# A change to a kernel

A Trainium2 kernel in raw Bass. Each change is traced through the code before it is run; then its result is given, and at the end why.

## The inputs

From the reference program:

~~~python
D_MODEL = 1024
BATCH = 1
SEQ = 256
DEPTH = 1
D_MIX = D_MODEL
D_POOL = D_MIX // 2
D_ATTN = D_MIX - D_POOL
POOL_WINDOWS = (2, 4, 8, 16)
N_POOL_GROUPS = len(POOL_WINDOWS)
POOL_GROUP_DIM = D_POOL // N_POOL_GROUPS
HEAD_DIM = 64
N_HEADS = D_ATTN // HEAD_DIM
DILATION_PAIRS = ((128, 1), (512, 4), (2048, 16))
Q_BLOCK = 128
D_PROJ_IN = D_POOL + 3 * D_ATTN
D_FF = 2816
N_MOD = 9
EPS = 1e-6
DEPTH_2 = 2
N_MIXERS = 2
N_HEADS_2 = D_MODEL // HEAD_DIM
MIX_WIDTH = N_HEADS_2 * HEAD_DIM
N_KV_A = max(1, N_HEADS_2 // 8)
N_KV_B = max(1, N_HEADS_2 // 4)
WINDOW = 128
MOBA_BLOCK = 256
MOBA_TOPK = 3
MOBA_Q_CHUNK = 16
ROPE_THETA = 10000.0
NORM_EPS = 1e-5
NEG = -1e30
N_LAYERS_A = (DEPTH_2 + 1) // 2
N_LAYERS_B = DEPTH_2 // 2
IN_A = 2 * MIX_WIDTH + 2 * N_KV_A * HEAD_DIM
IN_B = 2 * MIX_WIDTH + 2 * N_KV_B * HEAD_DIM
_drawn_inputs = setup_inputs
def setup_inputs(seed=0):
    out = dict(first_inputs(seed))
    for name, value in second_inputs(seed + 1).items():
        if name != "x":
            out[name + "_2"] = value
    return out
def setup_inputs(seed=0):
    import zlib
    import numpy as np
    out = dict(_drawn_inputs(seed))
    spreads = {}
    factors = {'b_ada': 2.69,
     'g_ffn1': 7.367,
     'g_mix': 4.872,
     'pool_scale': 5.284,
     'g_ffn2': 7.279,
     'norm_g_2': 8.0,
     'sinks_a_2': 5.317,
     'final_g_2': 2.943}
    for name, (base, spread) in spreads.items():
        noise = np.random.default_rng([zlib.crc32(name.encode()), seed]).standard_normal(out[name].shape)
        drawn = base * np.exp(spread * noise) if base else spread * noise
        out[name] = jnp.asarray(drawn.astype(out[name].dtype))
    for name, factor in factors.items():
        out[name] = (out[name] * factor).astype(out[name].dtype)
    return out
~~~

## The kernel

This version passes the check below. Parts that the changes do not touch are left out, as marked.

~~~python
from contextlib import ExitStack
import numpy as np
import concourse.bass as bass
from concourse import mybir
F32 = mybir.dt.float32
F32R = mybir.dt.float32r
ALU = mybir.AluOpType
ACT = mybir.ActivationFunctionType
AX_X = mybir.AxisListType.X
P = 128
S = 256
D = 1024
DC = D // P
F = 2816
UC = 256
UNIT = DC * UC
FB = F // UC
# ... lines 18 to 21 left out
SCALE = HD ** -0.5
MOD_UNITS = 9 * D // UC
MOD_START = 2 * D // UC
SW = 384
C_IDENT, C_ROT, C_DIST, C_MULT, C_WIN, C_CAUSAL = 0, 128, 256, 640, 1024, 1408
# ... lines 27 to 49 left out
        out[:, C_COUNT + 16 * g:C_COUNT + 16 * (g + 1)] = w / np.minimum(np.arange(16) + 1, w)
    return out
# ... lines 52 to 65 stand in the diff
            for i in range(1, 4):
                order += [f"Q{i}", f"TPV{i - 1}", "ROTQ", f"Z{i}", f"SC{i}"]
            order += ["OUTA", "TPV3", "OUTB", "OUT1", "OUT2", "OUT3"]
        for what in order:
# ... lines 70 to 72 left out
            if kind in ("U", "K", "V", "KV", "Q", "Z", "W"):
                st.update(job=True, p=p, first=p == first_job)
# ... lines 75 to 82 left out
                    u += 1
            elif kind in ("ROTK", "ROTQ"):
# ... lines 85 to 92 stand in the diff
                y += 2
            elif kind in ("OUTA", "OUTB", "OUT"):
                st["u"] = u
                st["first_y"] = first_y
                if kind != "OUTA":
# ... lines 98 to 101 left out
        for st, after in zip(steps, steps[1:]):
            st["next"] = after
        if name == "pool":
            u += 3 * FB
        plans[name] = steps
# ... lines 107 to 112 stand in the diff
def build(nc, x, c, w_ada, b_ada, g_ffn1, w1_gate, w1_up, w1_down, g_mix, w_in, w_pool, pool_scale, w_out,
          g_ffn2, w2_gate, w2_up, w2_down, g_final, norm_g_2, w_in_a_2, sinks_a_2, w_in_b_2, w_out_2,
          final_g_2, shape_consts, out):
    with ExitStack() as ctx:
        def sb(name, shape, dt=F32):
            return ctx.enter_context(nc.sbuf_tensor(name, shape, dt))
        def sem(name):
            return ctx.enter_context(nc.semaphore(name))
# ... lines 121 to 123 left out
        ada = sb("ada", [P, 2, DC, UC])
        macc = sb("macc", [P, 2, UC])
# ... lines 126 to 150 left out
        ones = sb("ones", [P, P])
# ... lines 152 to 155 left out
        cT = sb("cT", [P, DC])
# ... lines 157 to 170 left out
        acc = [ctx.enter_context(nc.psum_tensor(f"acc{i}", [P, 512], F32)) for i in range(4)]
        sc = [ctx.enter_context(nc.psum_tensor(f"sc{i}", [P, 512], F32)) for i in range(2)]
        tp0 = ctx.enter_context(nc.psum_tensor("tp0", [P, 512], F32))
        stat = ctx.enter_context(nc.psum_tensor("stat", [P, 512], F32))
# ... lines 175 to 178 left out
        mod0_ps, mod1_ps, mod2_ps = sc[1][:, 0:16], stat[:, S:S + 4], sc[0][:, 0:4]
        rope_c, rope_s = tn[:, 0:2], tn[:, 2:4]
        rowsA = kd[0:72, 0, 0:P]
        rowsB = kd[0:60, 1, 0:P]
# ... lines 183 to 190 left out
        c_mul = cT[:, :].unsqueeze(2).to_broadcast([P, DC, UC])
# ... lines 192 to 199 left out
        rows_in = sem("rows_in")
        x_in = sem("x_in")
        ada0_in = [sem(f"ada0_in{s}") for s in range(5)]
        ada_in = [sem(f"ada_in{s}") for s in range(2)]
        set_done = sem("set_done")
        rows_t = sem("rows_t")
        gains_done = sem("gains_done")
# ... lines 207 to 212 stand in the diff
        res_done = sem("res_done")
        sq_done = sem("sq_done")
# ... lines 215 to 233 left out
        sm_read = sem("sm_read")
# ... lines 235 to 259 left out
        w_ada_v = by_chunk(w_ada[0])
# ... lines 261 to 271 left out
        def head_place(mixer, local):
            kv = {"pool": local // 2, "window": local // 8, "causal": local // 4}[mixer]
            v = {"pool": local, "window": local // 8, "causal": local // 4}[mixer]
            return local % 2, kv, HD * v
        @block.sync
        def _(sp):
            def load_unit(u, view, add=0, reps=None):
                if u >= NS or reps is not None:
# ... lines 280 to 330 stand in the diff
                            continue
                        n = st["i"] if st["kind"] != "OUTB" else 0
                        if st["kind"] in ("OUTB", "OUT"):
                            load_unit(st["u"], out_w[name][:, :, n * UC:(n + 1) * UC])
                        else:
# ... lines 336 to 342 stand in the diff
                    sp.dma_start(sinks[:, :], sinks_a_2.to_broadcast([P, 16])).then_inc(late_in, 16)
            for j in range(4):
                sp.wait_ge(res_out, j + 1)
                sp.dma_start(out[0].rearrange("(b p) n -> p b n", p=P)[:, :, j * UC:(j + 1) * UC],
                             xo[:, :, j * UC:(j + 1) * UC]).then_inc(out_sent, 16)
            sp.wait_ge(out_sent, 64)
        @block.gpsimd
        def _(pool):
            steps = [0]
            def link(ins):
                steps[0] += 1
# ... lines 354 to 371 stand in the diff
                slope = 2.0 ** (-8.0 * (h + 1) / 8)
                link(nc.gpsimd.tensor_scalar(alibi[:, h % 2], consts[:, C_DIST:C_DIST + SW], -slope, None, ALU.mult))
                nc.gpsimd.tensor_tensor(alibi[:, h % 2], alibi[:, h % 2], consts[:, C_MULT:C_MULT + SW],
                                        ALU.add).then_inc(alibi_done, 1)
            def pooling(g):
                src = tmp[:, g]
                own = tmp[:, g, 8:8 + S]
                for i in range(g + 1):
                    to = pw[:, i % 2]
                    link(nc.gpsimd.tensor_tensor(to[:, 8:8 + S], src[:, 8:8 + S], src[:, 8 - 2 ** i:8 - 2 ** i + S],
                                                 ALU.add))
                    src = to
                win = src[:, 8:8 + S]
                link(nc.gpsimd.tensor_scalar(win, win, 1.0 / 2 ** (g + 1), None, ALU.mult))
                link(nc.gpsimd.tensor_tensor(win[:, 0:16], win[:, 0:16],
                                             consts[:, C_COUNT + 16 * g:C_COUNT + 16 * (g + 1)], ALU.mult))
                ins = nc.gpsimd.tensor_tensor(own, win, own, ALU.subtract)
                ins.then_inc(pooled, 1)
                pool.wait_ge(pooled, g + 1)
            pool.wait_ge(tables_in, 16)
            bias(0)
            bias(1)
            pool.wait_ge(hlo_done, FB)
            link(nc.gpsimd.memset(tmp[:, :, 0:8], 0.0))
            for st in PLANS["pool"]:
                if st["kind"] == "U":
                    pool.wait_ge(job_out, st["p"] + 1)
                    pooling(2 * st["i"])
                    pooling(2 * st["i"] + 1)
# ... lines 401 to 410 stand in the diff
                if u >= UNITS:
                    return
                n = 16 * (u // NS + 1)
                act.wait_ge(landed[u % NS], n + 16 * reps if reps is not None else n)
                nc.scalar.activation(whi[:, u % NS], raw[:, u % NS], ACT.Copy).then_inc(hi_done, 1)
# ... lines 416 to 423 left out
            def deviation(k):
                act.wait_ge(ss_done, DC * (k + 1))
                eps = tiny[:, 0:1] if k <= 3 else tiny[:, 1:2]
                nc.scalar.activation(std[:, :], ss_ps, ACT.Sqrt, bias=eps, scale=1.0 / D).then_inc(std_done, 1)
            def norm_high(k):
                for m in range(DC):
# ... lines 430 to 435 stand in the diff
                pair = bank[:, :].rearrange("p (b n) -> p b n", b=2)
                kind, i, mixer = st["kind"], st["i"], st["mixer"]
                if kind == "U":
                    ins = nc.scalar.activation(tmp[:, 2 * i:2 * i + 2, 8:8 + S], pair, ACT.Copy)
                elif kind == "K":
                    to = kd[:, 2 * i:2 * i + 2] if mixer == "pool" else kraw[:, :, :]
                    ins = nc.scalar.activation(to, pair, ACT.Copy)
                elif kind == "V":
                    ins = nc.scalar.activation(vv[:, :, UC * i:UC * (i + 1)], pair, ACT.Copy)
                elif kind == "KV":
# ... lines 446 to 448 left out
                elif kind == "Q":
                    ins = nc.scalar.activation(qT[:, :, :] if mixer == "pool" else qraw[:, :, :], pair, ACT.Copy,
                                               scale=SCALE)
# ... lines 452 to 455 left out
                else:
                    if i:
                        act.wait_ge(ylo_done, st["y"])
                    for n in range(2):
                        ch = 48 + 2 * i + n
# ... lines 461 to 464 left out
                if kind == "W":
                    act.wait_ge(job_out, st["p"] + 1)
                    nc.scalar.activation(yhi[:, 2 * i:2 * i + 2], kraw[:, :, :], ACT.Copy).then_inc(yhi_done, 1)
                else:
                    high(st["u"] + NS)
            def duplicate(st):
                act.wait_ge(rope_done, st["r"] + 1)
                for half in range(2):
                    for src in range(2):
                        if st["mixer"] == "window":
                            to, of = kd[64 * half:64 * half + 64, src], kraw[64 * src:64 * src + 64, 0]
                        else:
                            to, of = kd[64 * half:64 * half + 64, src::2], kraw[64 * src:64 * src + 64, :]
# ... lines 478 to 491 left out
            def probabilities(st, n):
                h = st["h"] + n
                act.wait_ge(tp_done, h + 1)
                nc.scalar.activation(probT[:, h % 2], tp[h % 2][:, 0:SW], ACT.Copy).then_inc(pt_done, 1)
            def outputs(st, early):
# ... lines 497 to 499 left out
                for n in range(2):
# ... lines 501 to 503 left out
                    nc.scalar.activation(yhi[:, y_chunk(st, n)], og[:, g % 2], ACT.Copy).then_inc(yhi_done, 1)
            def mixer(name):
                before = None
                for st in PLANS[name]:
# ... lines 508 to 523 left out
                    elif st["kind"] in ("OUTB", "OUT"):
# ... lines 525 to 527 left out
                        else:
                            k = MIX_NORM[name] + 1
                            act.wait_ge(delta, DC * RESIDUAL[k] + 2 * j + 2)
                            if j == 0:
# ... lines 532 to 537 stand in the diff
                done = (FB * 3 - 1) * f
                def silu(i, reps=None):
                    add = reps if reps is not None else 0
                    if n0 + i > 0:
                        act.wait_ge(hid_done, n0 + i + add)
                    nc.scalar.activation(silu_g, sc[0][:, :].rearrange("p (b n) -> p b n", b=2),
                                         ACT.Silu).then_inc(silu_done, 1)
                def hidden_high(i, reps=None):
                    act.wait_ge(hid_done, n0 + i + 1 + (reps if reps is not None else 0))
                    nc.scalar.activation(hhi[:, :, :], hidden, ACT.Copy).then_inc(hhi_done, 1)
# ... lines 548 to 553 left out
                with act.Fori(0, FB - 1) as j:
                    u = base + 2
# ... lines 556 to 561 left out
                    hidden_high(1, reps=j)
                    high(u + 5, reps=j)
# ... lines 564 to 580 stand in the diff
            high(2)
            ffn(0)
# ... lines 583 to 605 left out
            nc.scalar.activation(fst[:, 1], fst[:, 0], ACT.Sqrt, bias=tiny[:, 1:2], scale=1.0 / D).then_inc(fstd_done, 1)
        @block.vector
        def _(dve):
# ... lines 609 to 613 left out
            def low(u, reps=None):
                if u >= UNITS:
                    return
                dve.wait_ge(hi_done, u + 1 + (3 * reps if reps is not None else 0))
                nc.vector.tensor_tensor(wlo[:, u % NS], raw[:, u % NS], whi[:, u % NS].bitcast(F32),
                                        ALU.subtract).then_inc(lo_done, 1)
            def residual(k, chunks=range(DC)):
                for m in chunks:
# ... lines 622 to 626 left out
                    else:
                        gate = mod[:, 40 + m:41 + m] if k == 2 else gate_h[:, k // 2, m:m + 1]
# ... lines 629 to 631 left out
            def normalise(k):
                dve.wait_ge(std_done, k + 1)
                link(nc.vector.reciprocal(rstd[:, :], std[:, :]))
                for m in range(DC + 1):
                    if m < DC:
                        if k == 3:
                            nc.vector.scalar_tensor_tensor(out=hT[:, m], in0=hT[:, m], scalar=norm_gain(k, m),
                                                           in1=rstd[:, :], op0=ALU.mult,
                                                           op1=ALU.mult).then_inc(res_done, 1)
# ... lines 641 to 643 left out
                        nc.vector.scalar_tensor_tensor(out=tn[:, m % 4], in0=hT[:, m], scalar=norm_gain(k, m),
                                                       in1=rstd[:, :], op0=ALU.mult, op1=ALU.mult).then_inc(t_done, 1)
                    if m > 0 and k != 3:
                        n = m - 1
                        dve.wait_ge(nhi_done, DC * tnum[k] + n + 1)
                        nc.vector.scalar_tensor_tensor(out=nlo[:, n], in0=tn[:, n % 4], scalar=norm_shift(k, n),
# ... lines 650 to 666 stand in the diff
                return nc.vector.scalar_tensor_tensor(
                    out=coefA[:, k], in0=mod[:, 24 * k + 8:24 * k + 16], scalar=1.0,
                    in1=gainT[:, gain_col[k]:gain_col[k] + 8], op0=ALU.add, op1=ALU.mult)
            def job(st):
# ... lines 671 to 675 left out
                elif st["kind"] == "Q" and st["next"]["kind"] in ("TPV", "ROTK") or st["kind"] == "Z":
# ... lines 677 to 679 left out
            def rope(st):
# ... lines 681 to 684 left out
                if one:
                    src, ps = kraw[:, 0], rot_ps[:, 0:S]
                    a, b, to, co, si = rope_c[:, 0], rope_s[:, 0], kraw[:, 0], cos1, sin1
                else:
                    src = kraw[:, :, :] if st["kind"] == "ROTK" else qraw[:, :, :]
                    ps = rot_ps[:, :].rearrange("p (b n) -> p b n", b=2)
                    a, b, co, si = rope_c, rope_s, cos2, sin2
                    to = kraw[:, :, :] if st["kind"] == "ROTK" else qT[:, :, :]
                nc.vector.tensor_tensor(a, src, co, ALU.mult).then_inc(dve_step, 1)
# ... lines 694 to 696 left out
                nc.vector.tensor_tensor(to, a, b, ALU.add).then_inc(rope_done, 1)
            def masked_max(st, n):
# ... lines 699 to 704 left out
                else:
                    at = C_WIN if st["mixer"] == "window" else C_CAUSAL
# ... lines 707 to 711 left out
                ins.then_inc(sm_read, 1)
                dve.wait_ge(sm_read, h + 1)
                if st["mixer"] == "window":
                    head = st["local"] + n
                    nc.vector.tensor_scalar(nm[:, s], mx[:, s], sinks[:, head:head + 1], -1.0, ALU.max,
                                            ALU.mult).then_inc(nm_done, 1)
                else:
                    nc.vector.tensor_scalar(nm[:, s], mx[:, s], -1.0, None, ALU.mult).then_inc(nm_done, 1)
# ... lines 720 to 730 left out
            def outputs(st):
                for n in range(2):
# ... lines 733 to 742 left out
                    ch = y_chunk(st, n)
# ... lines 744 to 746 left out
            def mixer(name):
                before, query = None, None
                for st in PLANS[name]:
# ... lines 750 to 771 left out
                    elif kind == "TPV":
# ... lines 773 to 775 left out
                    elif kind in ("OUTB", "OUT"):
                        if name != "causal":
                            residual(MIX_NORM[name] + 1, range(2 * st["i"], 2 * st["i"] + 2))
# ... lines 779 to 784 stand in the diff
            def gate(st):
                dve.wait_ge(job_out, st["p"] + 1)
                pair = acc[st["p"] % 2][:, :].rearrange("p (b n) -> p b n", b=2)
                nc.vector.scalar_tensor_tensor(out=sz[:, :, :], in0=sz[:, :, :], scalar=1.0, in1=pair, op0=ALU.add,
                                               op1=ALU.mult).then_inc(z_done, 1)
            def ffn(f):
                base, n0 = FFN_UNIT[f], FB * f
                done = (FB * 3 - 1) * f
                up_ps = sc[1][:, :].rearrange("p (b n) -> p b n", b=2)
                def hidden_product(i, reps=None):
                    add = reps if reps is not None else 0
                    dve.wait_ge(silu_done, n0 + i + 1 + add)
                    if n0 + i > 0:
                        dve.wait_ge(hlo_done, n0 + i + add)
                    nc.vector.tensor_tensor(hidden, silu_g, up_ps, ALU.mult).then_inc(hid_done, 1)
                def hidden_low(i, reps=None):
                    dve.wait_ge(hhi_done, n0 + i + 1 + (reps if reps is not None else 0))
                    nc.vector.tensor_tensor(hlo[:, :, :], hidden, hhi[:, :, :].bitcast(F32),
                                            ALU.subtract).then_inc(hlo_done, 1)
                low(base + 3)
                dve.wait_ge(ffn_used, done + 2)
# ... lines 806 to 813 stand in the diff
                    dve.wait_ge(ffn_used, 3 * j + (done + 4))
                    hidden_product(1, reps=j)
                    low(u + 4, reps=j)
# ... lines 817 to 831 stand in the diff
                low(base + 3 * FB + 2)
            nc.vector.memset(tiny[:, 0:1], EPS1)
# ... lines 834 to 837 left out
            nc.vector.tensor_copy(gainT[:, :], sc[0][:, 128:188]).then_inc(gains_done, 1)
            dve.wait_ge(c_done, 1)
# ... lines 840 to 845 stand in the diff
            link(coefficient(0))
# ... lines 847 to 853 left out
            dve.wait_ge(mod_done, 32)
# ... lines 855 to 864 left out
            nc.vector.tensor_reduce(fst[:, 0], fss[:, :, :], AX_X, ALU.add).then_inc(fsum_done, 1)
# ... lines 866 to 874 left out
        def _(pe):
            mm = nc.tensor.matmul
            def split_product(to, stat_hi, stat_lo, mov_hi, mov_lo, first, last):
                mm(to, stat_hi, mov_hi, start=first, stop=False, skip_group_check=True)
                mm(to, stat_hi, mov_lo, start=False, stop=False, skip_group_check=True)
                return mm(to, stat_lo, mov_hi, start=False, stop=last, skip_group_check=True)
            def sum_squares(k, m):
# ... lines 882 to 890 stand in the diff
                hi, lo = rows8(whi, slot), rows8(wlo, slot)
                order = [(m, ch) for m in chunks for ch in range(DC)]
                if k is not None:
                    order = [(m, ch) for ch in range(DC) for m in chunks]
                for m, ch in order:
                    if k is not None and m == 0:
                        pe.wait_ge(nlo_done, DC * tnum[k] + ch + 1)
                    at = slice(m * P, (m + 1) * P)
                    ins = split_product(bank[:, m * S:(m + 1) * S], hi[:, ch, at], lo[:, ch, at],
                                        nhi[:, ch], nlo[:, ch], ch == 0 and (k is None or m == 0), ch == DC - 1)
                return ins
            def project_rows(bank, slot, col, width, at0):
                hi, lo = rows8(whi, slot), rows8(wlo, slot)
                for b in range(2):
                    for ch in range(DC):
                        tok = slice(b * P, (b + 1) * P)
                        to = bank[:, at0 + b * width:at0 + (b + 1) * width]
# ... lines 908 to 948 left out
            def rotate(st):
# ... lines 950 to 954 left out
                if st["kind"] == "ROTK" and st["mixer"] == "window":
                    mm(rot_ps[:, 0:S], rotation, kraw[:, 0], start=True, stop=True).then_inc(rot_done, 1)
                else:
                    src = kraw if st["kind"] == "ROTK" else qraw
                    mm(rot_ps[:, :], rotation, src[:, :, :].rearrange("p b n -> p (b n)"), start=True,
                       stop=True).then_inc(rot_done, 1)
# ... lines 961 to 967 stand in the diff
                for n in heads:
                    h = st["h"] + n
                    half, kv, _ = head_place(st["mixer"], st["local"] + n)
                    if h >= 2:
                        pe.wait_ge(sm_read, h - 1)
                    part = slice(64 * half, 64 * half + 64)
                    mm(sc[h % 2][:, 0:P], qT[part, n // 2, 0:P], kd[part, kv, 0:P], start=True, stop=True)
                    mm(sc[h % 2][:, P:SW], qT[part, n // 2, P:S], kd[part, kv, :], start=True,
# ... lines 976 to 984 left out
            def values(st, n):
                h, g = st["h"] + n, st["g"] + n // 2
                half, _, col = head_place(st["mixer"], st["local"] + n)
# ... lines 988 to 991 left out
                to = o_ps[n // 2]
# ... lines 993 to 1008 left out
            def y_ready(st, ch):
                pe.wait_ge(ylo_done, st["first_y"] + (ch // 2 + 1 if ch < 4 else ch - 1)
                           if st["mixer"] == "pool" else st["first_y"] + ch + 1)
            def out_product(st, j, m, chunks, first, last):
                hi, lo = rows8(whi, st["u"] % NS), rows8(wlo, st["u"] % NS)
                at = slice(m * P, (m + 1) * P)
# ... lines 1015 to 1020 left out
            def out_rows(st, j, b, chunks, last):
                hi, lo = rows8(whi, st["u"] % NS), rows8(wlo, st["u"] % NS)
                tok = slice(b * P, (b + 1) * P)
                to = acc[j][:, b * S:(b + 1) * S]
# ... lines 1025 to 1032 left out
            def residual_rows(j):
                for b in range(2):
                    for n in range(2):
                        at = b * S + n * P
# ... lines 1037 to 1079 left out
            def mixer(name):
                before = None
                for st in PLANS[name]:
# ... lines 1083 to 1085 left out
                    elif kind in ("ROTK", "ROTQ"):
                        rotate(st)
                    elif kind == "SC":
                        scores(st, (2, 3) if before["kind"] == "Z" else range(4))
                    elif kind == "TPV":
                        attend(st, before["kind"] == "Q")
# ... lines 1092 to 1097 stand in the diff
            def ffn(f):
                base, n0, k = FFN_UNIT[f], FB * f, FFN_NORM[f]
                def gate(u, i, reps=None, norm=None):
                    add = reps if reps is not None else 0
                    pe.wait_ge(lo_done, u + 1 + 3 * add)
                    if n0 + i > 0:
                        pe.wait_ge(silu_done, n0 + i + add)
                    project(sc[0], u % NS, norm).then_inc(ffn_used, 1)
                def up(u, i, reps=None):
                    add = reps if reps is not None else 0
                    pe.wait_ge(lo_done, u + 1 + 3 * add)
                    if n0 + i > 0:
                        pe.wait_ge(hid_done, n0 + i + add)
                    project(sc[1], u % NS).then_inc(ffn_used, 1)
                def down(u, i, reps=None):
                    add = reps if reps is not None else 0
                    hi, lo = rows2(whi, u % NS), rows2(wlo, u % NS)
                    pe.wait_ge(lo_done, u + 1 + 3 * add)
                    pe.wait_ge(hlo_done, n0 + i + 1 + add)
                    for m in range(DC):
                        for n in range(2):
                            at = slice(m * P, (m + 1) * P)
                            ins = split_product(acc[m // 2][:, (m % 2) * S:(m % 2 + 1) * S], hi[:, n, at], lo[:, n, at],
                                                hhi[:, n], hlo[:, n], False, False)
                        yield m, ins
                gate(base, 0, norm=k)
# ... lines 1124 to 1129 stand in the diff
                    for m, ins in down(base + 4, 0, reps=j):
# ... lines 1131 to 1143 stand in the diff
                sum_squares(k + 1, DC - 2)
                sum_squares(k + 1, DC - 1)
            pe.wait_ge(consts_in, 16)
            pe.wait_ge(rows_in, 128)
            nc.tensor.transpose(sc[0][:, 0:72], rowsA, ident[0:72, 0:72]).then_inc(rows_t, 1)
            nc.tensor.transpose(sc[0][:, 128:188], rowsB, ident[0:60, 0:60]).then_inc(rows_t, 1)
            pe.wait_ge(x_in, 16)
            for m in range(DC):
                for b in range(2):
                    at = (m % 2) * S + b * P
# ... lines 1154 to 1168 stand in the diff
            pe.wait_ge(tables_in, 16)
            mixer("pool")
# ... lines 1171 to 1186 left out
        for st in PLANS[name]:
# ... lines 1188 to 1210 left out
~~~

## The check

Each version is built for the chip and then run in the instruction-level simulator with its race detector on. The run must end, and the outputs must be finite and agree with the reference within bounds. A version can fail by a data race, a semaphore race, a deadlock, NaN or inf, wrong values, a read of memory that it has not written, or a refusal by the build. The simulator fills memory that was never written with NaN and refuses most reads of bytes that still belong to an earlier tile.

## Change 1, to the kernel above

~~~diff
--- before.py
+++ after.py
@@ -52,14 +52,16 @@
 MIX_NORM = {"pool": 1, "window": 4, "causal": 5}
 def mixer_plan():
     u, p, r, h, g, y, z = 3 * FB, 0, 0, 0, 0, 0, 0
+    mods = MOD_START
     plans = {}
     for name in ("pool", "window", "causal"):
         steps = []
         first_job, first_head, first_pair, first_y, first_rot = p, h, g, y, r
         if name == "pool":
-            order = ["U0", "U1", "MOD28", "K0", "K1", "V0", "V1", "Q0", "SC0",
-                     "W0", "W1", "MAC30", "MAC31", "Q1", "TPV0", "SC1",
-                     "OUTA", "TPV1", "OUTB", "MOD30", "MAC32", "MAC33", "OUT1", "OUT2", "MOD32", "OUT3"]
+            order = ["U0", "U1", "K0", "MAC20", "K1", "V0", "MOD20", "V1", "MAC22", "Q0", "SC0",
+                     "W0", "W1", "MOD22", "MAC24", "Q1", "TPV0", "SC1",
+                     "OUTA", "TPV1", "OUTB", "MOD24", "MAC26", "OUT1", "MOD26", "MAC28", "OUT2",
+                     "MOD28", "MAC30", "OUT3", "MOD30"]
         else:
             order = ["KV0", "Q0"] if name == "window" else ["K0", "V0", "Q0"]
             order += ["ROTK", "ROTQ", "Z0", "SC0"]
@@ -85,8 +87,11 @@
                 st.update(r=r, p=p - 1 if kind == "ROTQ" else first_job)
                 r += 1
             elif kind == "SC":
-                st.update(h=h, local=h - first_head, rots=r)
+                st.update(h=h, local=h - first_head, rots=r, mods=mods)
                 h += 4
+            elif kind == "MOD":
+                st["h"] = h
+                mods = i + 2
             elif kind == "TPV":
                 st.update(h=first_head + 4 * i, g=g, y=y, local=4 * i)
                 g += 2
@@ -107,6 +112,15 @@
     assert u == 3 * FB + 12 + 3 * FB + 13 + 14
     return plans, u
 PLANS, UNITS = mixer_plan()
+ADA_SLOT = {a: 1 if 9 <= a < 20 else a % 2 for a in range(MOD_START, MOD_UNITS)}
+def ada_landings(a):
+    return 16 * sum(ADA_SLOT[n] == ADA_SLOT[a] for n in range(MOD_START, a + 1))
+def by_act(a):
+    return a % 3 != 2 if a < MOD_START else 20 <= a < 32 and a % 2 == 1
+def products(a, act):
+    return sum(by_act(n) == act for n in range(a + 1))
+def slot_before(a):
+    return max([n for n in range(MOD_START, a) if ADA_SLOT[n] == ADA_SLOT[a]], default=-1) + 1
 FFN_UNIT = (0, 3 * FB + 12)
 FFN_NORM = (0, 2)
 RESIDUAL = {1: 0, 2: 1, 3: 2, 5: 3}
@@ -207,6 +221,7 @@
         c_done = sem("c_done")
         x_t = sem("x_t")
         prod_done = sem("prod_done")
+        aprod_done = sem("aprod_done")
         macc_done = sem("macc_done")
         mod_cols = sem("mod_cols")
         mod_done = sem("mod_done")
@@ -280,51 +295,63 @@
                     sp.wait_ge(lo_done, u - NS + 1 + (3 * reps if reps is not None else 0))
                 sp.dma_start(raw[:, u % NS, :].rearrange("p (c n) -> p c n", c=view.shape[1]),
                              view).then_inc(landed[u % NS], 16)
-            def load_ada(a, col, reps=None):
-                if a >= 10 or reps is not None:
-                    sp.wait_ge(macc_done, a - 9 + (2 * reps if reps is not None else 0))
-                sp.dma_start(ada[:, a % 2], w_ada_v[:, :, bass.ds(col, UC)]).then_inc(ada_in[a % 2], 16)
+            def load_ada(a, reps=None):
+                col = a * UC if reps is None else reps * UC + a * UC
+                if slot_before(a):
+                    sp.wait_ge(macc_done, slot_before(a) + (reps if reps is not None else 0))
+                sp.dma_start(ada[:, ADA_SLOT[a]], w_ada_v[:, :, bass.ds(col, UC)]).then_inc(ada_in[ADA_SLOT[a]], 16)
+            sp.dma_start(rowsB[52:60, :], c.rearrange("a (k p) -> (a k) p", p=P)).then_inc(rows_in, 16)
+            sp.dma_start(rowsB[0:8, :], g_ffn1.rearrange("a (k p) -> (a k) p", p=P)).then_inc(rows_in, 16)
             sp.dma_start(consts[:, 0:P], shape_consts[:, 0:P]).then_inc(consts_in, 16)
             sp.dma_start(rowsA, b_ada.rearrange("a (k p) -> (a k) p", p=P)).then_inc(rows_in, 16)
             sp.dma_start(xo[:, :, :], x[0].rearrange("(b p) n -> p b n", p=P)).then_inc(x_in, 16)
             for a in range(MOD_START):
                 if a >= 5:
-                    sp.wait_ge(mod_cols, a - 4)
+                    sp.wait_ge(macc_done, a - 4)
                 sp.dma_start(start_slots[a % 5], w_ada_v[:, :, a * UC:(a + 1) * UC]).then_inc(ada0_in[a % 5], 16)
-                if a == 5:
-                    sp.wait_ge(mod_cols, 4)
+                if a == 6:
+                    sp.wait_ge(macc_done, 4)
                     load_unit(0, ffn_w[0][0][:, :, 0:UC])
-            sp.wait_ge(mod_cols, 5)
+            sp.wait_ge(macc_done, 5)
             load_unit(1, ffn_w[0][1][:, :, 0:UC])
-            sp.wait_ge(mod_cols, MOD_START)
+            sp.wait_ge(macc_done, 6)
+            load_ada(8)
+            sp.wait_ge(macc_done, MOD_START)
             for f in range(2):
                 base = FFN_UNIT[f]
                 gate, up, down = ffn_w[f]
                 if f == 1:
                     load_unit(base, gate[:, :, 0:UC])
                     load_unit(base + 1, up[:, :, 0:UC])
+                    load_ada(32)
+                    load_ada(33)
                 first = f == 0
                 if first:
                     sp.dma_start(rows8(raw, 2), gate[:, :, UC:2 * UC]).then_inc(landed[2], 16)
+                    load_ada(9)
                     load_unit(3, up[:, :, UC:2 * UC])
                     load_unit(4, down[:, 0:2, :])
-                    load_ada(8, 8 * UC)
-                    load_ada(9, 9 * UC)
                     sp.dma_start(consts[:, P:C_END], shape_consts[:, P:C_END]).then_inc(tables_in, 16)
-                with sp.Fori(1 if first else 0, FB - 1) as j:
-                    u = base + 2
-                    load_unit(u, gate[:, :, bass.ds(j * UC + UC, UC)], reps=j)
-                    load_unit(u + 1, up[:, :, bass.ds(j * UC + UC, UC)], reps=j)
-                    load_unit(u + 2, down[:, bass.ds(j * 2, 2), :], reps=j)
-                    if first:
-                        load_ada(8, j * 2 * UC + 8 * UC, reps=j)
-                        load_ada(9, j * 2 * UC + 9 * UC, reps=j)
+                for start, end in ((1, FB - 1),) if first else ((0, 2), (2, FB - 1)):
+                    with sp.Fori(start, end) as j:
+                        u = base + 2
+                        load_unit(u, gate[:, :, bass.ds(j * UC + UC, UC)], reps=j)
+                        load_unit(u + 1, up[:, :, bass.ds(j * UC + UC, UC)], reps=j)
+                        load_unit(u + 2, down[:, bass.ds(j * 2, 2), :], reps=j)
+                        if first:
+                            load_ada(10, reps=j - 1)
+                    if end == 2:
+                        load_ada(34)
+                        load_ada(35)
+                if first:
+                    load_ada(19)
                 load_unit(base + 32, down[:, 2 * (FB - 1):2 * FB, :])
                 if first:
-                    load_ada(28, 28 * UC)
-                    load_ada(29, 29 * UC)
+                    load_ada(20)
+                    load_ada(21)
                     sp.dma_start(wpool[:, :, :], w_pool[0].rearrange("g c d -> c g d")).then_inc(wpool_in, 16)
-                    ada_after = {3 * FB + 2: (30, 31), 3 * FB + 9: (32, 33), 3 * FB + 11: (34, 35)}
+                    ada_after = {3 * FB + 5: (22, 23), 3 * FB + 8: (24, 25), 3 * FB + 9: (26, 27),
+                                 3 * FB + 10: (28, 29), 3 * FB + 11: (30, 31)}
                 for name in ("pool",) if first else ("window", "causal"):
                     for st in PLANS[name]:
                         if "u" not in st or st["kind"] == "OUTA":
@@ -336,7 +363,7 @@
                             at = first_col[name][st["kind"]] + n * UC
                             load_unit(st["u"], in_w[name][:, :, at:at + UC])
                         for a in ada_after.get(st["u"], ()):
-                            load_ada(a, a * UC)
+                            load_ada(a)
                 if first:
                     sp.dma_start(fgain[:, :], final_g_2.rearrange("(a n) -> a n", a=1).to_broadcast([P, D])
                                  ).then_inc(late_in, 16)
@@ -354,18 +381,23 @@
                 ins.then_inc(pool_step, 1)
                 pool.wait_ge(pool_step, steps[0])
             def product(a, reps=None):
-                n = 16 * ((a - MOD_START) // 2 + 1)
-                pool.wait_ge(ada_in[a % 2], n + 16 * reps if reps is not None else n)
-                nc.gpsimd.tensor_tensor(ada[:, a % 2], ada[:, a % 2], c_mul, ALU.mult).then_inc(prod_done, 1)
+                to = ada[:, ADA_SLOT[a]]
+                pool.wait_ge(ada_in[ADA_SLOT[a]], ada_landings(a) + (16 * reps if reps is not None else 0))
+                nc.gpsimd.tensor_tensor(to, to, c_mul, ALU.mult).then_inc(prod_done, 1)
             nc.gpsimd.memset(ones[:, :], 1.0).then_inc(set_done, 1)
             nc.gpsimd.memset(zero_r[:, :].bitcast(F32), 0.0).then_inc(set_done, 1)
             nc.gpsimd.memset(pw[:, :, :], 0.0).then_inc(set_done, 1)
             pool.wait_ge(c_done, 1)
+            for a in range(MOD_START):
+                if not by_act(a):
+                    pool.wait_ge(ada0_in[a % 5], 16 * (a // 5 + 1))
+                    nc.gpsimd.tensor_tensor(start_slots[a % 5], start_slots[a % 5], c_mul,
+                                            ALU.mult).then_inc(prod_done, 1)
             product(8)
             product(9)
             with pool.Fori(0, FB - 1) as j:
                 product(10, reps=j)
-                product(11, reps=j)
+            product(20)
             def bias(h):
                 if h >= 2:
                     pool.wait_ge(sm_read, h - 1)
@@ -401,10 +433,10 @@
                 elif st["kind"] == "SC":
                     for h in range(max(2, 4 * st["i"]), 4 * st["i"] + 4):
                         bias(h)
-                elif st["kind"] == "MAC":
+                elif st["kind"] == "MAC" and st["i"] > 20:
                     product(st["i"])
-            product(34)
-            product(35)
+            for a in range(32, MOD_UNITS):
+                product(a)
         @block.scalar
         def _(act):
             def high(u, reps=None, by=None):
@@ -430,6 +462,16 @@
                     act.wait_ge(t_done, DC * tnum[k] + m + 1)
                     nc.scalar.activation(nhi[:, m], tn[:, m % 4], ACT.Identity,
                                          bias=norm_shift(k, m)).then_inc(nhi_done, 1)
+            def product(a):
+                if a < MOD_START:
+                    to = start_slots[a % 5]
+                    act.wait_ge(ada0_in[a % 5], 16 * (a // 5 + 1))
+                else:
+                    to = ada[:, ADA_SLOT[a]]
+                    act.wait_ge(ada_in[ADA_SLOT[a]], ada_landings(a))
+                for ch in range(DC):
+                    ins = nc.scalar.activation(to[:, ch], to[:, ch], ACT.Copy, scale=cT[:, ch:ch + 1])
+                ins.then_inc(aprod_done, 1)
             def job(st):
                 act.wait_ge(job_done, st["p"] + 1)
                 bank = acc[st["p"] % 2]
@@ -532,6 +574,8 @@
                                 load_sqrt(k)
                             squares(k, range(2 * j, 2 * j + 2))
                         high(st["u"] + NS)
+                    elif st["kind"] == "MAC":
+                        product(st["i"] + 1)
                     before = st
             def ffn(f):
                 base, n0 = FFN_UNIT[f], FB * f
@@ -564,17 +608,23 @@
                 load_sqrt(FFN_NORM[f] + 1)
                 squares(FFN_NORM[f] + 1)
                 high(base + 3 * FB + 2)
-            act.dma_start(rowsB[52:60, :], c.rearrange("a (k p) -> (a k) p", p=P)).then_inc(rows_in, 16)
-            for at, g in ((0, g_ffn1), (8, g_mix), (16, g_ffn2), (32, norm_g_2), (48, pool_scale)):
+            for at, g in ((8, g_mix), (16, g_ffn2), (32, norm_g_2), (48, pool_scale)):
                 rows = g.rearrange("a (k p) -> (a k) p", p=P)
                 act.dma_start(rowsB[at:at + rows.shape[0], :], rows).then_inc(rows_in, 16)
             act.dma_start(rowsB[24:32, :], g_final.rearrange("(k p) -> k p", p=P)).then_inc(rows_in, 16)
             act.wait_ge(gains_done, 2)
             nc.scalar.activation(cT[:, :], gainT[:, 52:60], ACT.Silu).then_inc(c_done, 1)
             act.wait_ge(set_done, 4)
+            act.wait_ge(c_done, 1)
             load_sqrt(0)
+            product(0)
+            product(1)
             squares(0)
+            product(3)
             deviation(0)
+            product(4)
+            product(6)
+            product(7)
             high(0)
             norm_high(0)
             high(1)
@@ -650,17 +700,20 @@
                                                        in1=nhi[:, n].bitcast(F32), op0=ALU.add,
                                                        op1=ALU.subtract).then_inc(nlo_done, 1)
             def reduce_products(a, reps=None):
-                n = a - MOD_START + 1
-                dve.wait_ge(prod_done, n + (2 * reps if reps is not None else 0))
-                dve.wait_ge(mod_cols, a - 1 + (2 * reps if reps is not None else 0))
-                nc.vector.tensor_reduce(macc[:, a % 2], ada[:, a % 2].rearrange("p c n -> p n c"), AX_X,
+                add = reps if reps is not None else 0
+                dve.wait_ge(aprod_done if by_act(a) else prod_done, products(a, by_act(a)) + add)
+                slot = a % 2 if a < MOD_START else ADA_SLOT[a]
+                last = max([n for n in range(a) if (n % 2 if n < MOD_START else ADA_SLOT[n]) == slot], default=-1)
+                if last >= 0:
+                    dve.wait_ge(mod_cols, last + 1 + add)
+                src = start_slots[a % 5] if a < MOD_START else ada[:, slot]
+                nc.vector.tensor_reduce(macc[:, slot], src.rearrange("p c n -> p n c"), AX_X,
                                         ALU.add).then_inc(macc_done, 1)
             def mod_out(a, count=2, reps=None):
                 n = 2 * count
-                add = 2 * reps if reps is not None else 0
-                dve.wait_ge(mod_cols, a + count + add)
-                ps = mod0_ps if a == 0 else mod2_ps if 28 <= a < 34 else mod1_ps
-                at = 2 * a if reps is None else reps * 4 + 2 * a
+                dve.wait_ge(mod_cols, a + count + (reps if reps is not None else 0))
+                ps = mod0_ps if a == 0 else (mod2_ps if 20 <= a < 32 or a == 34 else mod1_ps)[:, 0:n]
+                at = 2 * a if reps is None else reps * 2 + 2 * a
                 nc.vector.tensor_tensor(mod[:, bass.ds(at, n)], ps, biasT[:, bass.ds(at, n)],
                                         ALU.add).then_inc(mod_done, count)
             def coefficient(k):
@@ -779,6 +832,7 @@
                         low(st["u"] + NS)
                     elif kind == "MAC":
                         reduce_products(st["i"])
+                        reduce_products(st["i"] + 1)
                     elif kind == "MOD":
                         mod_out(st["i"])
                     before = st
@@ -806,8 +860,14 @@
                 hidden_product(0)
                 low(base + 4)
                 hidden_low(0)
-                reduce_products(34 if f else 8)
-                reduce_products(35 if f else 9)
+                if f == 0:
+                    reduce_products(8)
+                    reduce_products(9)
+                    mod_out(8, 1)
+                else:
+                    reduce_products(32)
+                    reduce_products(33)
+                    mod_out(32)
                 with dve.Fori(0, FB - 1) as j:
                     u = base + 2
                     low(u + 3, reps=j)
@@ -817,15 +877,17 @@
                     hidden_low(1, reps=j)
                     low(u + 5, reps=j)
                     if f == 0:
-                        mod_out(8, reps=j)
+                        mod_out(9, 1, reps=j)
                         reduce_products(10, reps=j)
-                        reduce_products(11, reps=j)
                 if f == 1:
+                    reduce_products(34)
+                    reduce_products(35)
                     mod_out(34)
                     dve.wait_ge(mod_done, MOD_UNITS)
                     link(nc.vector.tensor_scalar(gate_h[:, 1], mod[:, 64:72], 0.5, None, ALU.mult))
                 else:
-                    dve.wait_ge(mod_done, 28)
+                    mod_out(19, 1)
+                    dve.wait_ge(mod_done, 20)
                     nc.vector.tensor_scalar(gate_h[:, 0], mod[:, 16:24], 0.5, None, ALU.mult)
                     link(coefficient(1))
                 residual(FFN_NORM[f] + 1)
@@ -840,6 +902,8 @@
             for m in range(DC):
                 dve.wait_ge(x_t, 2 * (m // 2) + 2)
                 nc.vector.tensor_copy(hT[:, m], acc[m // 2][:, (m % 2) * S:(m % 2 + 1) * S]).then_inc(res_done, 1)
+            for a in range(MOD_START):
+                reduce_products(a)
             low(0)
             mod_out(0, MOD_START)
             dve.wait_ge(mod_done, MOD_START)
@@ -882,9 +946,10 @@
                 pe.wait_ge(sq_done, DC * k + m + 1)
                 mm(ss_ps, ones[:, :], sq[:, m % 4], start=(m == 0), stop=(m == DC - 1)).then_inc(ss_done, 1)
             def mod_sum(a, to, reps=None):
-                pe.wait_ge(macc_done, a - MOD_START + 1 + (2 * reps if reps is not None else 0))
+                pe.wait_ge(macc_done, a + 1 + (reps if reps is not None else 0))
+                slot = a % 2 if a < MOD_START else ADA_SLOT[a]
                 for n in range(2):
-                    ins = mm(to[:, n:n + 1], macc[:, a % 2, n * P:(n + 1) * P], ones[:, 0:1],
+                    ins = mm(to[:, n:n + 1], macc[:, slot, n * P:(n + 1) * P], ones[:, 0:1],
                              start=True, stop=True)
                 ins.then_inc(mod_cols, 1)
             def project(bank, slot, k=None, chunks=(0, 1)):
@@ -961,7 +1026,7 @@
             def scores(st, heads):
                 if st["mixer"] == "pool":
                     pe.wait_ge(job_out, st["jobs"])
-                    pe.wait_ge(mod_done, 30)
+                    pe.wait_ge(mod_done, st["mods"])
                 else:
                     pe.wait_ge(rope_done, st["rots"])
                     pe.wait_ge(kd_done, 1 if st["mixer"] == "window" else 2)
@@ -1092,6 +1157,8 @@
                     elif kind in ("OUTA", "OUTB", "OUT"):
                         out_step(st)
                     elif kind == "MOD":
+                        if st["h"]:
+                            pe.wait_ge(sm_read, st["h"])
                         mod_sum(st["i"], mod2_ps[:, 0:2])
                         mod_sum(st["i"] + 1, mod2_ps[:, 2:4])
                     before = st
@@ -1124,6 +1191,11 @@
                 up(base + 1, 0)
                 for bank in acc:
                     mm(bank[:, :], zero_r[:, 0:P], zero_r[:, :], start=True, stop=False, skip_group_check=True)
+                if f == 0:
+                    mod_sum(8, mod1_ps[:, 0:2])
+                else:
+                    mod_sum(32, mod1_ps[:, 0:2])
+                    mod_sum(33, mod1_ps[:, 2:4])
                 with pe.Fori(0, FB - 1) as j:
                     gate(base + 2, 1, reps=j)
                     up(base + 3, 1, reps=j)
@@ -1131,13 +1203,16 @@
                         if m == DC - 1:
                             ins.then_inc(ffn_used, 1)
                     if f == 0:
-                        mod_sum(8, mod1_ps[:, 0:2], reps=j)
-                        mod_sum(9, mod1_ps[:, 2:4], reps=j)
-                if f == 1:
-                    mod_sum(34, mod1_ps[:, 0:2])
-                    mod_sum(35, mod1_ps[:, 2:4])
+                        pe.wait_ge(mod_done, 9 + j)
+                        mod_sum(9, mod1_ps[:, 0:2], reps=j)
+                if f == 0:
+                    pe.wait_ge(mod_done, 19)
+                    mod_sum(19, mod1_ps[:, 0:2])
                 for m, ins in down(base + 32, FB - 1):
                     ins.then_inc(delta, 1)
+                    if f == 1 and m == 1:
+                        mod_sum(34, mod2_ps[:, 0:2])
+                        mod_sum(35, mod2_ps[:, 2:4])
                     if m >= 3 and m % 2:
                         sum_squares(k + 1, m - 3)
                         sum_squares(k + 1, m - 2)
@@ -1154,15 +1229,9 @@
                     ins = nc.tensor.transpose(acc[m // 2][:, at:at + P], xo[:, b, m * P:(m + 1) * P], ident)
                 ins.then_inc(x_t, 1)
             pe.wait_ge(set_done, 4)
-            pe.wait_ge(c_done, 1)
             for a in range(MOD_START):
-                pe.wait_ge(ada0_in[a % 5], 16 * (a // 5 + 1))
-                for n in range(2):
-                    for ch in range(DC):
-                        ins = mm(mod0_ps[:, 2 * a + n:2 * a + n + 1], start_slots[a % 5][:, ch, n * P:(n + 1) * P],
-                                 cT[:, ch:ch + 1], start=(ch == 0), stop=(ch == DC - 1))
-                ins.then_inc(mod_cols, 1)
-                if a == 3:
+                mod_sum(a, mod0_ps[:, 2 * a:2 * a + 2])
+                if a == 1:
                     for m in range(DC):
                         sum_squares(0, m)
             ffn(0)
~~~

### Trace

Step 1. Hunks in order.
- Plan: the pool mixer's `order` moves MAC/MOD steps, one MAC now covering two units. SC steps gain `mods`, MOD steps gain `h`.
- Helpers: `ADA_SLOT`, `ada_landings`, `by_act`, `products`, `slot_before`.
- New semaphore `aprod_done`.
- SP: c and g_ffn1 rows move here; start loads wait on `macc_done`; `load_ada` uses slots; the loop is split for f == 1; `ada_after` gets new keys.
- Pool: products for 2, 5, 8 to 20, even 22 to 30, and 32 to 35.
- ACT: `product(a)` over ada or start slots, at start-up and at MAC steps.
- DVE: `reduce_products` and `mod_out` re-indexed, with calls at start, in both ffns, and two per MAC.
- PE: `mod_sum` takes `macc` and ones for all units. The PSUM outputs are sc[1] 0:16, stat S:S+4 and sc[0] 0:4. `scores` waits `mods`; MOD waits `sm_read`.

Step 2. Constants. MOD_START = 8, MOD_UNITS = 36, FB = 11. NS is not printed, but a loop of three units per trip uses a fixed `u % NS` while `landed` rises by 16 per trip, so NS = 3. `rows_in` still reaches 128: three DMAs on SP (c, g_ffn1, rowsA) and five on ACT make eight.

Step 3. Start-up. ACT forms 0, 1, 3, 4, 6, 7 and Pool forms 2, 5. DVE `reduce_products(3)` waits aprod 3 and mod_cols 2. PE gives mod_cols 2 before its sum_squares block. ACT `squares(0)` lies between product(1) and product(3), and PE reaches sum_squares after `a == 1`, so neither blocks the other. SP loads 5, 6 and 7 at macc 1, 2 and 3. The wait for macc 4 before load 7 needs only unit 3. Does `load_ada(8)` overwrite a live start slot? It follows macc 6, when start slot 0 (units 0 and 5) is free. The definition of `start_slots` is left out, so which slot is `ada[:, 0]` is not visible. No block is seen here.

Step 4. ACT product operands: SBUF fp32 with a [P, 1] scale from `cT`. The added `act.wait_ge(c_done, 1)` covers the same-engine read of cT. The increment sits on the last of eight instructions, and ACT's queue is strict FIFO. Legal.

Step 5. ffn(0). Landings are 16 for unit 8, 16 for unit 9, 32 + 16j for 10 + j, and 176 for 19. SP j = 1 loads unit 10 after macc 10; j = 9 loads 18 after macc 18; `load_ada(19)` waits 19. Pool's prod_done gives 3 for unit 8, 4 for 9, 5 + j for 10 + j and 14 for 19, as `products` says. PE trip j waits mod_done 9 + j, then writes stat 0:2 of mod1. For j = 0 that is after `mod_out(8, 1)`, and for j = 9 after mod_done 18. The final `mod_sum(19)` waits 19. Could sum_squares hit the stat bank while DVE reads unit 19? It waits for squares of the residual, which DVE issues after its `wait_ge(mod_done, 20)`. Ordered.

Step 6. sc[0] in the pool mixer. SC0 waits mod_done 22 and SC1 waits 24, so scores follow `mod_out`. MOD22 waits sm_read 4, and the later MODs wait 8. Between MOD24 and MOD26, DVE issues reduce(26) after `mod_out(24)`, and `mod_sum(26)` waits macc 27 in a strict FIFO. The residual's columns 40:48 come from units 20 to 23, covered by SC1's wait.

Step 7. Does SP's new `ada_after` form a cycle with unit loads? First the unit numbers. The assertion gives the pool 12 units from 33: U0 33, U1 34, K0 35, K1 36, V0 37, V1 38, Q0 39, Q1 40, OUTB 41, OUT1 42, OUT2 43, OUT3 44. W takes none, since its ACT branch skips `high(st["u"] + NS)`, and eight jobs plus four outputs make twelve.
- Key 38: `load_ada(22)` waits macc 21, from MAC20. DVE's earlier needs reach `low(38)` at K0, and unit 38 is already issued. Open.
- Key 41: units 24, 25 wait macc 23, 24, from MAC22, after `low(41)` at V1. Issued. Open.
- Key 42: units 26, 27 wait macc 25, 26, from MAC24, after `low(42)` at Q0. Issued. Open.

Step 8. Key 43: `(28, 29)`. SP issues unit 43, then `load_ada(28)`. `slot_before(28)`: the last unit in slot 0 is 26, so the wait is `macc_done >= 27`. DVE increments once per unit in sequence, so the 27th is `reduce_products(26)`, in step MAC26. The order is `"OUTA", "TPV1", "OUTB", "MOD24", "MAC26", "OUT1"`. DVE at OUTB runs residual, then `low(st["u"] + NS)` = low(44), before MAC26.

low(44) waits hi_done 45. ACT's high(44), at its own OUTB, waits landed[2] >= 16 * (44 // 3 + 1) = 240. Slot 2 has landed units 2, 5, ..., 41: fourteen loads, 224. Unit 44 is issued by SP only after `load_ada(28)` and `load_ada(29)`, as the loop over `ada_after.get(st["u"], ())` follows each load_unit.

Step 9. Can anything break the ring? `low` returns early only for u >= UNITS, which is 84. The `low` line belongs to the branch of `kind in ("OUTB", "OUT")`, and its line number, 779, directly follows the residual line. No other queue loads a unit, and no other instruction increments macc_done. So SP waits for DVE's MAC26, DVE for ACT's high(44), and ACT for SP's unit 44. The old table keyed 42 to units whose slots were freed by MAC30 and MAC31, before Q1, and keyed 44 to slots freed by MAC32 and MAC33, after low(44) but before low(45). It had no ring.

Step 10. Key 44 would have the same fault: unit 30 waits macc 29 from MAC28, which DVE reaches after OUT1's low(45), and unit 45 is loaded after it.

Step 11. ffn(1), briefly. `load_ada(34)` waits macc 33 after units up to 52. DVE reaches reduce(32) after low(49), so that part is open. mod_sum(34) reuses sc[0] after down's hlo wait, hence after the last silu.

Step 12. Weighing. The products, counts and PSUM reuse before the pool outputs hold on the printed lines; only the start-slot alias is unseen. The ring at OUTB is certain on every schedule: SP at macc 27, ACT at landed[2] = 240, DVE at hi_done 45. The forecast is that the run stops there in deadlock.

Verdict before the run: it deadlocks (chance of passing: 4 in 100).

### Result

The version deadlocked.

~~~text
DeadlockException: Deadlock detected!
simulate(): machine quiescent with 9 timeline(s) still parked — deadlock:
  Core 0: DVE waits for ACT, ACT waits for SP, SP waits for DVE.
  The program has branches, so an instruction said to be still to come may never run.
  Core 0: DVE is stuck at I-1459 (TensorTensor, kernel.py:668): hi_done (Sem103) is 33 and must be >= 34. ACT I-588 (Activation, kernel.py:447) adds 1 on each pass of its loop, and ACT is stuck in that loop at I-595; 45 more instructions would add to it.
  Core 0: ACT is stuck at I-595 (Activation, kernel.py:447): landed0 (Sem100) is 176 and must be >= 192. SP I-135 (DMACopy, kernel.py:296) would add 16, but comes 2 instructions after I-132, where SP is stuck; 15 more instructions would add to it.
  Core 0: SP is stuck at I-132 (DMACopy, kernel.py:302): macc_done (Sem126) is 19 and must be >= 20. DVE I-1484 (TensorReduce, kernel.py:710) adds 1 on each pass of its loop, and DVE is stuck in that loop at I-1459; 16 more instructions would add to it.
  Core 0: PL is stuck at I-360 (Memset, kernel.py:427): hlo_done (Sem139) is 10 and must be >= 11. DVE I-1461 (TensorTensor, kernel.py:856) adds 1 on each pass of its loop, and DVE is stuck in that loop at I-1459; 2 more instructions would add to it.
  Core 0: PE is stuck at I-2878 (EventSemaphore, just before k
~~~

## Trying a fix

The message, cut in its PE line, shows SP at macc_done 19 needing 20, ACT at landed0 176 needing 192, and DVE at hi_done 33 needing 34. `load_ada(21)` has `slot_before(21)` = 20 and needs reduction 19, in DVE's last trip behind low(33) and low(34). SP loads units 33 and 34 only afterwards: a ring, set off by `load_ada(21)` placed before the plan loop. It needs to follow unit 34; moving DVE's reduction earlier would reorder its PSUM handover. The same slip stands at key 43: ada 28 needs reduction 26 behind low(44), so key 44. At key 44, ada 30 needs reduction 28 behind low(45), so it goes after ffn(1)'s first two units and before ada 32. Steps 8 and 10 found these later rings.

~~~diff
--- before.py
+++ after.py
@@ -324,4 +324,6 @@
                     load_unit(base, gate[:, :, 0:UC])
                     load_unit(base + 1, up[:, :, 0:UC])
+                    load_ada(30)
+                    load_ada(31)
                     load_ada(32)
                     load_ada(33)
@@ -349,8 +351,7 @@
                 if first:
                     load_ada(20)
-                    load_ada(21)
                     sp.dma_start(wpool[:, :, :], w_pool[0].rearrange("g c d -> c g d")).then_inc(wpool_in, 16)
-                    ada_after = {3 * FB + 5: (22, 23), 3 * FB + 8: (24, 25), 3 * FB + 9: (26, 27),
-                                 3 * FB + 10: (28, 29), 3 * FB + 11: (30, 31)}
+                    ada_after = {3 * FB + 1: (21,), 3 * FB + 5: (22, 23), 3 * FB + 8: (24, 25),
+                                 3 * FB + 9: (26, 27), 3 * FB + 11: (28, 29)}
                 for name in ("pool",) if first else ("window", "causal"):
                     for st in PLANS[name]:
~~~

Each ada load now follows every unit that DVE lowers before the reduction it waits for: 34 for ada 21, 44 for 28, 45 for 30, 46 for 32. Those unit loads need only earlier lows, and both slots keep their landing order, so counts stay valid. Later loads could still meet an order in the left-out mixer lines, and PSUM reuse after the first FFN has not yet run. The closed rings outweigh these risks. Chance of passing: 83 in 100.

The patched version passed the check.

The pass confirms that the order is free of deadlock in the simulator; the patched version was not run on a chip. The patch cures the fault and keeps the new slots and split products, giving up some early loading of ada 21 and 28 to 31. No run tested the moves of 28 to 31 alone. "would reorder its PSUM handover" is false: a reduction can move while `mod_out` stays, and PE's `mod_done` waits guard the columns.

## Why change 1 failed

A slot wait in SP's queue is safe only if the reduction it needs precedes, in DVE's order, every `low` whose unit is queued behind it. The kernel before the change loaded units 28 and 29 here; two units per trip let them wait for units 26 and 27, reduced in trip j = 8, ahead of unit 33's `low`. The ring closes on every schedule, so a chip would hang too (not run).

The trace in hindsight. The outcome was right, the cause wrong: the run stopped in `ffn(0)`, before the pool mixer's outputs. No step tested `load_ada(21)`; step 5 ended at `load_ada(19)`, and step 7 began with key 38.

Step 12 is false where it puts the stop at the OUTB ring: "SP at macc 27, ACT at landed[2] = 240, DVE at hi_done 45". The run never got that far.

The rings of steps 8 and 10 hold on a recount but were not run.

Step 9 gives UNITS as 84, which is false: by the assertion it is 33 + 12 + 33 + 13 + 14 = 105. The early return in `low` is not reached at unit 44 either way.

Step 2 inferred NS = 3; the `landed0` count for unit 33 fits it. Step 3's slot alias rests on left-out lines and cannot be settled from the printed code; the passing run, with the race detector on, reported no race there.

To carry over. When prefetches into a reused slot share one issuing queue with the weight loads, check each slot wait, those between two loops included: the reduction it needs must precede, in the consumer's order, every step needing a load queued behind that wait. Redo this when the slot map or units per trip change.
